# A change to a kernel

A Trainium2 kernel in raw Bass. Each change is traced through the code before it is run; then its result is given, and at the end why.

## The inputs

From the reference program:

~~~python
D_MODEL = 1024
BATCH = 1
SEQ = 256
DEPTH = 1
CTX_LEN = 256
GRID_W = 64
D_MIX = D_MODEL
RW_WIDTH = D_MIX // 2
RW_HEAD = 64
RW_HEADS = RW_WIDTH // RW_HEAD
DECAY_LORA = 64
AAA_LORA = 64
MLA_WIDTH = D_MIX - RW_WIDTH
MLA_HEADS = 8
QK_NOPE = 64
QK_ROPE = 32
QK_DIM = QK_NOPE + QK_ROPE
V_HEAD = MLA_WIDTH // MLA_HEADS
Q_LORA = 384
KV_LORA = 256
AXIS_DIM = QK_ROPE // 2
ROPE_THETA = 10000.0
Q_BLOCK = 128
NORM_EPS = 1e-6
LNX_EPS = 64e-5
ATTN_SCALE = QK_DIM ** -0.5
N_SHIFT = 3 * RW_WIDTH + 2 * DECAY_LORA + 2 * AAA_LORA
MLA_LAT = Q_LORA + KV_LORA + QK_ROPE
D_IN = N_SHIFT + RW_WIDTH + MLA_LAT + MLA_WIDTH
SPLITS = (N_SHIFT, N_SHIFT + RW_WIDTH, N_SHIFT + RW_WIDTH + MLA_LAT)
DEPTH_2 = 2
CHUNK = 64
SSM_WIDTH = D_MODEL // 4
SSM_GROUP = 16
SSM_GROUPS = SSM_WIDTH // SSM_GROUP
SSM_STATE = 64
GMLP_WIDTH = D_MODEL // 4
GMLP_HEADS = 4
GMLP_HEAD_DIM = GMLP_WIDTH // GMLP_HEADS
GMLP_WINDOW = 128
DIFF_WIDTH = D_MODEL // 2
DIFF_HEADS = 4
CONV_WIDTH = 3
def setup_inputs(seed=0):
    out = dict(first_inputs(seed))
    for name, value in second_inputs(seed + 1).items():
        if name != "x":
            out[name + "_2"] = value
    return out
def setup_inputs(seed=0):
    import zlib
    import numpy as np
    out = dict(_drawn_inputs(seed))
    spreads = {}
    factors = {'rw_w2': 8.0,
     'rw_a0': 7.277,
     'rw_kk': 5.737,
     'rw_ka': 6.059,
     'rw_lnx_g': 4.962,
     'rw_lnx_b': 8.0,
     'mla_q_norm_g': 8.0,
     'mla_kv_norm_g': 8.0,
     'mla_w_uq': 2.908,
     'ssm_a_re_2': 64.0,
     'ssm_a_im_2': 29.216,
     'ssm_log_dt_2': 29.504,
     'ssm_b_re_2': 40.856,
     'ssm_b_im_2': 43.128,
     'ssm_c_re_2': 40.608,
     'ssm_c_im_2': 41.2,
     'ssm_b_glu_2': 43.393,
     'gmlp_v_g_2': 5.746,
     'gmlp_b_s_2': 5.228,
     'q_norm_g_2': 4.509,
     'k_norm_g_2': 4.938,
     'subln_g_2': 4.937,
     'ffn_norm_g_2': 3.231,
     'conv_b_2': 3.173}
    for name, (base, spread) in spreads.items():
        noise = np.random.default_rng([zlib.crc32(name.encode()), seed]).standard_normal(out[name].shape)
        drawn = base * np.exp(spread * noise) if base else spread * noise
        out[name] = jnp.asarray(drawn.astype(out[name].dtype))
    for name, factor in factors.items():
        out[name] = (out[name] * factor).astype(out[name].dtype)
    return out
~~~

## The kernel

This version passes the check below. Parts that the changes do not touch are left out, as marked.

~~~python
from contextlib import ExitStack
from itertools import count as count_from
import math
import numpy as np
import concourse.bass as bass
from concourse import mybir
ALU = mybir.AluOpType
ACT = mybir.ActivationFunctionType
F32 = mybir.dt.float32
U8 = mybir.dt.uint8
AX_X = mybir.AxisListType.X
MUL, ADD, SUB, MAX, POW = ALU.mult, ALU.add, ALU.subtract, ALU.max, ALU.pow
P = 128
D = 1024
SEQ = 256
KD = D // P
RW, HEAD, HEADS = 512, 64, 8
RB = RW // P
N_SHIFT = 3 * RW + 256
Q_LORA, KV_LORA, ROPE = 384, 256, 32
QK = 96
ATTN_SCALE = QK ** -0.5
LNX_EPS = 64e-5
EPS = 1e-6
DECAY = math.exp(-0.5)
DEPTH = 2
SSM, GROUPS, STATE = 256, 16, 64
ST = GROUPS * STATE // P
D_FF = 2816
FB = D_FF // P
PAIRS = 2
UP_TILES = FB // PAIRS
DOWN_K = 4
DOWN_TILES = -(-FB // DOWN_K)
RING_1, RING_2 = 3, 4
SLOT = KD * 512
TWO_PI = 2.0 * math.pi
TWO_PI_DOWN = 6.2831845
ROUND = 1.5 * 2.0 ** 23
PI_PARTS = (6.28125, 0.0019350051879882812, TWO_PI - 6.28125 - 0.0019350051879882812)
GELU_C = math.sqrt(2.0 / math.pi)
# ... lines 42 to 52 left out
CONST = {}
# ... lines 54 to 60 left out
N_CONST = at
def shape_constants():
    c = np.zeros((P, N_CONST), np.float32)
    i = np.arange(P)
    def put(name, a):
        c[:a.shape[0], CONST[name]:CONST[name] + a.shape[1]] = a
# ... lines 67 to 76 left out
    tok = np.arange(SEQ)
# ... lines 78 to 85 left out
    put("time", np.tile(np.arange(256, dtype=np.float32), (P, 1)))
# ... lines 87 to 102 left out
def weight_tiles(w):
    tiles = []
    def add(name, src, k, cols):
        s = src.rearrange("(k p) n -> p k n", p=P)
        half = (k + 1) // 2
        tiles.append((name, [((0, half * cols), (half, cols), s[:, 0:half, :]), ((half * cols, k * cols), (k - half, cols), s[:, half:k, :])]))
    def add_ada(n):
        add(("ada", n), w["ada_w"][0, :, 512 * n:512 * n + 512], KD, 512)
# ... lines 111 to 138 left out
PROJ = [[("w", 0, 0, 128, 512), ("a", 0, 128, 128, 512), ("g", 0, 256, 128, 256), ("g", 1, 384, 128, 256)],
# ... lines 140 to 145 left out
MU_BLOCK = {"r": 0, "k": 4, "v": 8, "w": 12, "a": 13}
SHIFTED = [(k, i) for tile in PROJ for k, i, *_ in tile if k in MU_BLOCK]
GATES = [(k, i) for tile in PROJ for k, i, *_ in tile if k in ("g", "gm")]
LATENTS = [(k, i) for tile in PROJ for k, i, *_ in tile if k in ("cq", "ckv", "kr")]
US = {key: n + 1 for n, key in enumerate(SHIFTED)}
ORDER = ((2, 3, 0, 1), (3, 2, 1, 0))
LEVELS = 6
SEMAPHORES = """angle_raw a_bar_sc act_T angle b_spread bk_ch bonus_in c0 c_masked c_silu c_tanh consts crow d_bias d_hat d_rstd d_var
 d_w decays derived dt_exp e_made g_tanh gelu_in gelu_tanh h0 hp_pads k_tok kk_rn kk_sq kkf lam_exp lam_sum
 levels lora lw_in m_bias m_prob mix_gmlp mix_rw mix_ssm mod_cols out_done p2_load pads params_1 params_2 q2
 q_tok qk_rot qk_rstd qk_var rotated rotated_used rstd_1 rstd_a rstd_f rstd_lat s_in scanned sine ssq ssq_a
 ssq_f tables u_theta us var_1 var_a var_f vec_step vg_n vg_rstd vg_var weights_used x1 x_in xs xs_a y_cubic
 y_gelu y_hat y_rstd y_tanh y_var""".split()
def build(nc, w, consts, levels, out):
    tiles = weight_tiles(w)
    index = {name: n for n, (name, _) in enumerate(tiles)}
    first_2 = index[("in2", 0, 0)]
# ... lines 163 to 170 left out
    with ExitStack() as ctx:
        def sb(name, shape, dt=F32):
            return ctx.enter_context(nc.sbuf_tensor(name, shape, dt))
# ... lines 174 to 180 left out
        small = sb("small", [P, 512])
        NW = 30600
        work = sb("work", [P, NW])
        def take_work(at, *shape):
            n = int(np.prod(shape))
            assert at + n <= NW, (at, n)
            v = work[:, at:at + n]
            if len(shape) > 1:
                names = "abcd"[:len(shape)]
                v = v.rearrange(f"p ({' '.join(names)}) -> p {' '.join(names)}", **{k: m for k, m in zip(names, shape)})
            return v
        def C(name, n=P, rows=P):
            return con[0:rows, CONST[name]:CONST[name] + n]
        def col(name, n=1, i=0):
            a = COLS_1[name] + i
            return prm[:, a:a + n]
        bank = [ctx.enter_context(nc.psum_tensor(f"bank{b}", [P, 512], F32)) for b in range(8)]
        S = {n: ctx.enter_context(nc.semaphore(n)) for n in SEMAPHORES}
        bank_full = [ctx.enter_context(nc.semaphore(f"bank_full{b}")) for b in range(8)]
        bank_free = [ctx.enter_context(nc.semaphore(f"bank_free{b}")) for b in range(8)]
        slot_full = [ctx.enter_context(nc.semaphore(f"slot_full{s}")) for s in range(RING_2)]
        turns = {"short": 0, "long": 0}
        place = {}
        def turn(key, pool="short"):
            first, n = (0, 6) if pool == "short" else (6, 2)
            b, use = first + turns[pool] % n, turns[pool] // n
            turns[pool] += 1
            assert key not in place, key
            place[key] = (b, use + 1)
            return bank_free[b], use
        def bank_of(key):
            return bank[place[key][0]]
        def filling(key):
            return bank_full[place[key][0]], 1
        def when_full(key):
            return bank_full[place[key][0]], place[key][1]
        def emptying(key):
            return bank_free[place[key][0]], 1
        def when_empty(key):
            return bank_free[place[key][0]], place[key][1]
        vec_steps = count_from(1)
        def slot(n):
            s = slot_of[n]
            return ring[:, s * SLOT:(s + 1) * SLOT] if s < RING_1 else work[:, NW - (RING_2 - s) * SLOT:NW - (RING_2 - s - 1) * SLOT]
        usw, usa = take_work(0, 512), take_work(512, 512)
        kk = take_work(1024, RB, 512)
        kb = take_work(3072, RB, 512)
# ... lines 228 to 230 left out
        state = take_work(10240, 2, RB, 64)
# ... lines 232 to 253 left out
        lora = take_work(29576, 2, 512)
# ... lines 255 to 264 left out
        b_ch, k_ch = take_work(A0 + 2048, RB, P), take_work(A0 + 2560, RB, P)
        b_tok, k_tok = take_work(A0 + 3072, 2, 512), take_work(A0 + 4096, 2, 512)
        QM, AK = take_work(A0 + 5120, 2, 8, P), take_work(A0 + 7168, 2, 8, P)
        RBm, RKm = take_work(A0 + 9216, 2, 8, P), take_work(A0 + 11264, 2, 8, P)
        NT = take_work(A0 + 13312, 2, 2, 4, P)
        TM, XM = take_work(A0 + 15360, 2, 4, P), take_work(A0 + 16384, 2, 4, P)
        thw, LL = take_work(A0 + 17408, RB, P), take_work(A0 + 17920, RB, P)
        tha, E0 = vb[:, :, 256:384], vb[:, :, 384:512]
# ... lines 273 to 312 left out
        def shift_dest(key):
            kind, i = key
            return {"w": usw, "a": usa}[kind] if kind in "wa" else {"k": kb, "v": vb, "r": rb}[kind][:, i, :]
# ... lines 316 to 318 left out
        def k2(l, name, n=1, i=0):
            base = (COLS_2A["all"] + COLS_2B["all"]) * l
            if name in COLS_2A:
                return prm2[:, base + COLS_2A[name] + i:base + COLS_2A[name] + i + n]
            base += COLS_2A["all"]
            return prm2[:, base + COLS_2B[name] + i:base + COLS_2B[name] + i + n]
# ... lines 325 to 327 left out
        def _(pe):
# ... lines 329 to 331 left out
            def weights(name, *shape):
                n = index[name]
                assert n == used[0], (name, n, used[0])
                used[0] += 1
                pe.wait_ge(slot_full[slot_of[n]], 32 * fills[n])
                v = slot(n)[:, 0:int(np.prod(shape))]
                return v.rearrange("p (k n) -> p k n", k=shape[0])
            def weights_done(key=None, ins=None):
                if ins is not None:
                    ins.then_inc(S["weights_used"], 1)
                    partly[0] += 1
                released.append((bank_full[place[key][0]], place[key][1]) if ins is None else (S["weights_used"], partly[0]))
# ... lines 344 to 350 left out
            def modulation_rows(n):
                wt = weights(("ada", n), KD, 512)
                pe.wait_ge(*turn(("mod_row", n)))
                b = bank_of(("mod_row", n))
                for k in range(KD):
                    ins = mm(b[0:2, :], cc[:, k, :], wt[:, k, :], start=(k == 0), stop=(k == KD - 1))
                ins.then_inc(*filling(("mod_row", n)))
                weights_done(("mod_row", n))
            def modulation_columns(key, rows, ns):
                for n in ns:
                    pe.wait_ge(*when_empty(("mod_row", n)))
                pe.wait_ge(*turn(key))
                b = bank_of(key)
                for m in range(4 * len(ns)):
                    ins = tr(b[:, 2 * m:2 * m + 2], rows[0:2, P * m:P * m + P], ident[0:2, 0:2])
                ins.then_inc(*filling(key))
# ... lines 367 to 454 left out
            for k in range(RB):
                pe.wait_ge(*turn(("kk_x", k)))
                b = bank_of(("kk_x", k))
                mm(b[:, :], C("expand", 512, 8)[:, P * k:P * k + P], rn[0:8, :], start=True, stop=True).then_inc(*filling(("kk_x", k)))
            pe.wait_ge(S["q_tok"], 2)
            for j in range(4):
                pe.wait_ge(*turn(("qT", j)))
# ... lines 462 to 479 left out
            N = 2 * HEADS
            for i in range(N + 2):
                if i < N:
                    h, t = i // 2, i % 2
                    pe.wait_ge(*turn(("s", i)))
                    b = bank_of(("s", i))
                    mm(b[:, :], qT[0:QK, h, P * t:P * t + P], kT[0:QK, h, :], start=True, stop=True).then_inc(*filling(("s", i)))
                if 1 <= i <= N:
                    pe.wait_ge(S["m_prob"], i)
# ... lines 489 to 506 left out
                if i in (4, 9):
                    modulation_rows(4 if i == 4 else 5)
            modulation_columns("mod_gate", gate_rows, range(4, 6))
            pe.wait_ge(S["lora"], 32)
            pe.wait_ge(S["lw_in"], 1)
            pe.wait_ge(S["us"], US[("a", 0)])
            for i in range(4):
                emits = i >= 2
                for d in range(2):
                    c, n, lo = ORDER[d][i], 2 * i + d, 64 * d
                    for key, wl, src in (("lw", 0, usw), ("la", 1, usa)):
                        pe.wait_ge(*turn((key, n)))
                        b = bank_of((key, n))
                        for k in range(RB):
                            ins = mm(b[:, P * k:P * k + P], lora[lo:lo + 64, wl, P * k:P * k + P], src[lo:lo + 64, P * c:P * c + P],
                                     start=True, stop=True)
                        ins.then_inc(*filling((key, n)))
                for d in range(2):
                    n = 2 * i + d
                    pe.wait_ge(S["bk_ch"], n + 1)
                    pe.wait_ge(*turn(("bt", n)))
                    b = bank_of(("bt", n))
                    for k in range(RB):
# ... lines 530 to 536 left out
                    def gram(key, left, right):
                        pe.wait_ge(*turn(key))
                        b = bank_of(key)
                        lo = 64 * key[2]
                        for j in range(4):
                            ins = mm(b[:, P * j:P * j + P], left[lo:lo + 64, j, :], right[lo:lo + 64, j, :], start=True, stop=True)
                        ins.then_inc(*filling(key))
                    for g in range(2):
                        gram(("nt", n, g), b_ch, a_ch[:, d])
                        gram(("ak", n, g), k_ch, a_ch[:, d])
                        if emits:
                            gram(("rb", n, g), b_ch, r_ch[:, d])
                            gram(("rk", n, g), k_ch, r_ch[:, d])
                for g in range(2):
                    for d in range(2):
                        n, m = 2 * i + d, 4 * i + 2 * g + d
                        pe.wait_ge(S["q2"], m + 1)
                        pe.wait_ge(*turn(("t2", n, g)))
                        b = bank_of(("t2", n, g))
                        for j in range(4):
# ... lines 557 to 583 left out
                for d in range(2):
                    n, c = 2 * i + d, ORDER[d][i]
                    for g in range(2):
                        pe.wait_ge(*when_empty(("ak", n, g)))
                    if not i:
                        for t in range(4):
                            pe.wait_ge(*when_empty(("vtok", t)))
                    if i:
                        pe.wait_ge(S["s_in"], 2 * (i - 1) + d + 1)
                    for g in range(2):
                        pe.wait_ge(*turn(("rhs", n, g)))
# ... lines 595 to 663 left out
            def project_out(l, name, tag):
                for j in range(2):
                    wt = weights((name, j) if l is None else (name, l, j), KD, 512)
                    for t in range(2):
                        pe.wait_ge(*turn((tag, l, j, t)))
                        b = bank_of((tag, l, j, t))
                        for k in range(KD):
                            ins = mm(b[:, :], mixT[:, k, P * t:P * t + P], wt[:, k, :], start=(k == 0), stop=(k == KD - 1))
                        ins.then_inc(*filling((tag, l, j, t)))
                    weights_done((tag, l, j, 1))
# ... lines 674 to 680 left out
                def to_channels(key, norm):
                    pe.wait_ge(S["xs_a"], 2 * norm + 2)
                    for j in range(4):
                        pe.wait_ge(*turn((key, l, j)))
                        b = bank_of((key, l, j))
                        for i in range(2):
                            for t in range(2):
                                ins = tr(b[:, (2 * i + t) * P:(2 * i + t + 1) * P], xs2[:, t, P * (2 * j + i):P * (2 * j + i) + P], ident)
                        ins.then_inc(*filling((key, l, j)))
                    for j in range(4):
                        pe.wait_ge(*when_empty((key, l, j)))
# ... lines 692 to 700 left out
                def token_rows(n, cols, t):
                    if t == 0:
                        wt_now[0] = weights(("in2", l, n), KD, cols)
                    pe.wait_ge(*turn(("tok", l, n, t)))
                    b = bank_of(("tok", l, n, t))
                    for k in range(KD):
                        ins = mm(b[:, 0:cols], xnT[:, k, P * t:P * t + P], wt_now[0][:, k, :], start=(k == 0), stop=(k == KD - 1))
                    ins.then_inc(*filling(("tok", l, n, t)))
                    if t == 1:
                        weights_done(("tok", l, n, 1))
# ... lines 711 to 873 left out
        def _(act):
            A = nc.scalar
# ... lines 876 to 920 left out
            for blocks in PROJ:
                for kind, i, off, rows_, toks in blocks:
# ... lines 923 to 925 left out
                    if kind in MU_BLOCK:
# ... lines 927 to 931 left out
                        A.activation(ubuf[:, shifted % 2, 0:segs, 1:SEQ + 1], src, ACT.Copy)
                        A.activation(shift_dest(key), b[:, 0:toks], ACT.Identity, scale=small[:, 72 + m:73 + m]).then_inc(*emptying(key))
                        shifted += 1
                        if kind == "w":
                            act.wait_ge(S["us"], US[key])
                            A.activation(usw, usw, ACT.Tanh).then_inc(S["lw_in"], 1)
                    elif kind in ("g", "gm"):
                        if gated >= 2:
                            act.wait_ge(*when_empty(GATES[gated - 2]))
                        A.activation(gtmp[:, gated % 2, :], b[:, 0:SEQ], ACT.Tanh, scale=0.5).then_inc(S["g_tanh"], 1)
                        gated += 1
                    elif kind == "kr":
# ... lines 944 to 948 left out
                    if kind == "v":
                        act.wait_ge(S["kkf"], i + 1)
                        A.activation(sqk[:, i, :], kk[:, i, :], ACT.Square).then_inc(S["kk_sq"], 1)
            for t in range(4):
                act.wait_ge(*when_full(("vtok", t)))
                b = bank_of(("vtok", t))
                A.activation(vtok[:, t, :], b[:, :], ACT.Copy).then_inc(*emptying(("vtok", t)))
            act.wait_ge(S["rstd_lat"], 1)
            for t in range(2):
                for j, (a, e) in enumerate(((0, 480), (480, 768))):
                    act.wait_ge(*when_full(("q", t, j)))
                    b = bank_of(("q", t, j))
                    A.activation(qtok[:, t, a:e], b[:, 0:e - a], ACT.Copy, scale=small[:, 126 + t:127 + t]).then_inc(*emptying(("q", t, j)))
            for t in range(4):
                for j in range(2):
# ... lines 964 to 967 left out
                    A.activation(vm[:, t, SEQ * j:SEQ * j + SEQ].rearrange("p (h n) -> p h n", h=4), src[:, :, 64:128], ACT.Copy, scale=r)
                    A.activation(ktok[:, t, :].rearrange("p (h n) -> p h n", h=8)[:, 4 * j:4 * j + 4, 0:64], src[:, :, 0:64], ACT.Copy, scale=r).then_inc(*emptying(("kv", t, j)))
            for h in range(0, HEADS, 2):
                act.wait_ge(*when_full(("kT", h)))
                b = bank_of(("kT", h))
                A.activation(kT[0:QK, h, :], b[0:QK, :], ACT.Copy).then_inc(*emptying(("kT", h)))
            N = 2 * HEADS
# ... lines 975 to 980 left out
                    A.activation(prob[:, q, :], b[:, :], ACT.Exp, bias=small[:, 167 + q:168 + q], scale=ATTN_SCALE,
                                       accum_out=small[:, 170 + q:171 + q]).then_inc(*emptying(("s", i)))
                if i >= 1:
                    act.wait_ge(*when_full(("pT", i - 1)))
                    b = bank_of(("pT", i - 1))
                    A.activation(pT[:, (i - 1) % 2, :], b[:, :], ACT.Copy).then_inc(*emptying(("pT", i - 1)))
            for i in range(4):
                emits = i >= 2
                for d in range(2):
                    n = 2 * i + d
                    if n:
                        act.wait_ge(S["bk_ch"], n)
                    for key, dst, c0 in (("lw", thw, 88), ("la", tha, 96)):
                        act.wait_ge(*when_full((key, n)))
                        b = bank_of((key, n))
                        for k in range(RB):
                            ins = A.activation(dst[:, k, :], b[:, P * k:P * k + P], ACT.Tanh, scale=0.5, bias=small[:, c0 + RB * d + k:c0 + RB * d + k + 1])
                        ins.then_inc(*emptying((key, n)))
                    act.wait_ge(S["decays"], n + 1)
                    A.activation(small[:, 148 + 8 * d:156 + 8 * d], small[:, 132 + 8 * d:140 + 8 * d], ACT.Exp)
                    A.activation(a_ch[:, d], thw if d == 0 else LL, ACT.Exp, scale=1.0 if d == 0 else -1.0)
                    if emits:
                        A.activation(r_ch[:, d], LL if d == 0 else thw, ACT.Exp, scale=1.0 if d == 0 else -1.0)
                    A.activation(E0, LL if d == 0 else thw, ACT.Exp, scale=-1.0 if d == 0 else 1.0).then_inc(S["e_made"], 1)
                    for key, dst in (("bt", b_tok), ("kt", k_tok)):
                        act.wait_ge(*when_full((key, n)))
                        b = bank_of((key, n))
                        A.activation(dst[:, d, :], b[:, :], ACT.Copy).then_inc(*emptying((key, n)))
                for g in range(2):
                    for d in range(2):
                        key = ("t2", 2 * i + d, g)
                        act.wait_ge(*when_full(key))
                        b = bank_of(key)
                        A.activation(TM[:, d].rearrange("p a b -> p (a b)"), b[:, :], ACT.Copy).then_inc(*emptying(key))
                    for e in range(LEVELS):
# ... lines 1016 to 1041 left out
            def state_parameters(l):
                act.wait_ge(S["p2_load"], 16 * P2_DMAS * (l + 1))
                A.activation(small[:, 384:400], ldt_b, ACT.Exp).then_inc(S["dt_exp"], 1)
                act.wait_ge(S["u_theta"], l + 1)
                A.activation(small[:, 440:448], small[:, 432:440], ACT.Exp)
                A.activation(small[:, 464:480], small[:, 448:464], ACT.Sin, scale=TWO_PI_DOWN).then_inc(S["a_bar_sc"], 1)
            act.wait_ge(S["h0"], 2)
            for l in range(DEPTH):
                def square_sums(norm):
                    for t in range(2):
                        A.activation(junk2, xc[:, t, :], ACT.Square, accum_out=small[:, 256 + t:257 + t]).then_inc(S["ssq_a"], 1)
                        act.wait_ge(S["ssq_a"], 2 * norm + t + 1)
                def channels_even(key, gain):
                    for j in range(0, 4, 2):
                        act.wait_ge(*when_full((key, l, j)))
                        b = bank_of((key, l, j))
                        for i in range(2):
                            k = 2 * j + i
                            ins = A.activation(xnT[:, k, :], b[:, SEQ * i:SEQ * i + SEQ], ACT.Copy, scale=k2(l, gain, 1, k))
                        ins.then_inc(*emptying((key, l, j)))
# ... lines 1062 to 1150 left out
                def gelu_part(m):
                    act.wait_ge(S["gelu_in"], FB * l + m + 1)
                    A.activation(ge[:, m % 2, 1, :], ge[:, m % 2, 0, :], ACT.Tanh, scale=GELU_C).then_inc(S["gelu_tanh"], 1)
# ... lines 1154 to 1167 left out
        def _(vec):
            V = nc.vector
            TS, TT, STT, TC = V.tensor_scalar, V.tensor_tensor, V.scalar_tensor_tensor, V.tensor_copy
            def per(v, n, count):
                return v.rearrange("p (c o) -> p c o", o=1).to_broadcast([P, count, n])
            def rep(v, count):
                return v.rearrange("p (o n) -> p o n", o=1).to_broadcast([P, count, v.shape[1]])
# ... lines 1175 to 1179 left out
            def take_row(n, dst):
                vec.wait_ge(*when_full(("mod_row", n)))
                b = bank_of(("mod_row", n))
                TC(dst, b[0:2, :]).then_inc(*emptying(("mod_row", n)))
# ... lines 1184 to 1281 left out
            for t in range(4):
                TC(ktok[:, t, :].rearrange("p (h n) -> p h n", h=8)[:, :, 64:96], krt[:, t:t + 1, :].to_broadcast([P, 8, 32])).then_inc(S["k_tok"], 1)
            for t in range(2):
                vec.wait_ge(*when_empty(("q", t, 1)))
                rotate(qtok[:, t, :].rearrange("p (h n) -> p h n", h=8)[:, :, 64:96], t).then_inc(S["q_tok"], 1)
                vec.wait_ge(S["q_tok"], t + 1)
            vec.wait_ge(*when_full("rn_T"))
            b = bank_of("rn_T")
            TC(rn[0:8, :], b[0:8, :]).then_inc(*emptying("rn_T"))
            for k in range(RB):
                vec.wait_ge(*when_full(("kk_x", k)))
                b = bank_of(("kk_x", k))
                TT(kk[:, k, :], kk[:, k, :], b[:, :], MUL).then_inc(*emptying(("kk_x", k)))
            for j in range(4):
                vec.wait_ge(*when_full(("qT", j)))
                b = bank_of(("qT", j))
                TC(qT[0:QK, 2 * j:2 * j + 2, :].rearrange("p a b -> p (a b)"), b[0:QK, :]).then_inc(*emptying(("qT", j)))
            for h in range(1, HEADS, 2):
                vec.wait_ge(*when_full(("kT", h)))
                b = bank_of(("kT", h))
                TC(kT[0:QK, h, :], b[0:QK, :]).then_inc(*emptying(("kT", h)))
            N = 2 * HEADS
            def take_o(k):
                vec.wait_ge(*when_full(("o", k)))
                b = bank_of(("o", k))
                STT(out=mixT[:, 4 + k, :], in0=b[:, 0:SEQ], scalar=0.5, in1=gm[:, k, :], op0=MUL, op1=MUL).then_inc(*emptying(("o", k)))
            for i in range(N + 1):
                if i < N:
                    q = i % 3
                    vec.wait_ge(*when_full(("s", i)))
                    b = bank_of(("s", i))
                    V.tensor_reduce(small[:, 164 + q:165 + q], b[:, :], AX_X, MAX, negate=True).then_inc(S["vec_step"], 1)
                    vec.wait_ge(S["vec_step"], next(vec_steps))
                    TS(small[:, 167 + q:168 + q], small[:, 164 + q:165 + q], ATTN_SCALE, None, MUL).then_inc(S["m_bias"], 1)
# ... lines 1316 to 1330 left out
            TT(small[:, 64:72], b[:, 0, :], col("ada_b", 8, 16), ADD).then_inc(*emptying("mod_gate"))
            vec.wait_ge(S["levels"], 17)
            def gram(dst, key, mask):
                vec.wait_ge(*when_full(key))
                b = bank_of(key)
                TT(dst, b[:, :].rearrange("p (a b) -> p a b", a=4), rep(C(mask), 4), MUL).then_inc(*emptying(key))
            for i in range(4):
                emits = i >= 2
                for d in range(2):
                    n, c = 2 * i + d, ORDER[d][i]
                    tok = slice(P * c, P * c + P)
                    vec.wait_ge(*when_empty(("la", n)))
                    TS(thw, thw, -0.5 * DECAY, -0.5 * DECAY, MUL, ADD).then_inc(S["vec_step"], 1)
                    vec.wait_ge(S["vec_step"], next(vec_steps))
                    for k in range(RB):
                        ins = V.tensor_tensor_scan(LL[:, k, :], C("ones"), thw[:, k, :], 0.0, MUL, ADD)
                    ins.then_inc(S["vec_step"], 1)
                    vec.wait_ge(S["vec_step"], next(vec_steps))
                    dec = small[:, 132 + 8 * d:140 + 8 * d]
                    TC(dec[:, 0:4], LL[:, :, 63]).then_inc(S["vec_step"], 1)
                    vec.wait_ge(S["vec_step"], next(vec_steps))
                    TT(dec[:, 4:8], LL[:, :, 127], dec[:, 0:4], SUB).then_inc(S["vec_step"], 1)
                    vec.wait_ge(S["vec_step"], next(vec_steps))
                    TT(LL, LL, per(dec[:, 0:4], P, 4), SUB).then_inc(S["vec_step"], 1)
                    vec.wait_ge(S["vec_step"], next(vec_steps))
                    TT(thw, LL, thw, SUB).then_inc(S["decays"], 1)
                    if n:
                        vec.wait_ge(*when_full(("rk" if (n - 1) // 2 >= 2 else "ak", n - 1, 1)))
                    for k in range(RB):
                        TS(k_ch[:, k, :], tha[:, k, :], small[:, 104 + k:105 + k], small[:, 108 + k:109 + k], MUL, ADD).then_inc(S["vec_step"], 1)
                        vec.wait_ge(S["vec_step"], next(vec_steps))
                    STT(out=b_ch, in0=tha, scalar=1.0, in1=kk[:, :, tok], op0=ADD, op1=MUL).then_inc(S["vec_step"], 1)
                    vec.wait_ge(S["vec_step"], next(vec_steps))
                    TT(k_ch, k_ch, kb[:, :, tok], MUL).then_inc(S["vec_step"], 1)
                    vec.wait_ge(S["vec_step"], next(vec_steps))
                    vec.wait_ge(S["e_made"], n + 1)
                    STT(out=a_ch[:, d], in0=a_ch[:, d], scalar=-1.0, in1=kk[:, :, tok], op0=MUL, op1=MUL).then_inc(S["vec_step"], 1)
                    vec.wait_ge(S["vec_step"], next(vec_steps))
                    if emits:
                        TT(r_ch[:, d], r_ch[:, d], rb[:, :, tok], MUL).then_inc(S["vec_step"], 1)
                        vec.wait_ge(S["vec_step"], next(vec_steps))
                        if i == 2:
                            TC(kds[:, :, tok], k_ch).then_inc(S["vec_step"], 1)
                            vec.wait_ge(S["vec_step"], next(vec_steps))
                        else:
                            TT(kds[:, :, tok], kds[:, :, tok], k_ch, ADD).then_inc(S["vec_step"], 1)
                            vec.wait_ge(S["vec_step"], next(vec_steps))
                    if i:
                        inward = small[:, 148 + 8 * d + 4 * d:152 + 8 * d + 4 * d]
                        TT(state[:, d], state[:, d], per(inward, 64, 4), MUL).then_inc(S["s_in"], 1)
                    TT(k_ch, k_ch, E0, MUL).then_inc(S["vec_step"], 1)
                    vec.wait_ge(S["vec_step"], next(vec_steps))
                    STT(out=b_ch, in0=b_ch, scalar=0.5, in1=E0, op0=MUL, op1=MUL).then_inc(S["bk_ch"], 1)
                    side = "up" if d == 0 else "lo"
                    for g in range(2):
# ... lines 1386 to 1391 left out
                for g in range(2):
                    for d in range(2):
                        q = QM[:, d, 4 * g:4 * g + 4]
                        TT(q, NT[:, d, g], rep(C("up_1" if d == 0 else "lo_1"), 4), MUL).then_inc(S["vec_step"], 1)
                        vec.wait_ge(S["vec_step"], next(vec_steps))
                        TT(q, q, rep(C("ident"), 4), ADD).then_inc(S["q2"], 1)
                for g in range(2):
                    for e in range(LEVELS):
                        for d in range(2):
                            n = 2 * i + d
                            lower, upper = (rep(lev[:, P * (e + o):P * (e + o) + P], 4) for o in (0, LEVELS))
                            if e < LEVELS - 1:
                                key = ("p", n, g, e)
                                vec.wait_ge(*when_full(key))
                                b = bank_of(key)
                                V.copy_predicated(TM[:, d], lower if d == 0 else upper, b[:, :].rearrange("p (a b) -> p a b", a=4)).then_inc(*emptying(key))
                            key = ("pq", n, g, e)
                            vec.wait_ge(*when_full(key))
                            b = bank_of(key)
                            V.copy_predicated(QM[:, d, 4 * g:4 * g + 4], upper if d == 0 else lower, b[:, :].rearrange("p (a b) -> p a b", a=4)).then_inc(*emptying(key))
                for d in range(2):
                    key = ("sa", 2 * i + d)
                    vec.wait_ge(*when_full(key))
                    b = bank_of(key)
                    TC(sa_sb[:, d, :], b[:, :]).then_inc(*emptying(key))
                for d in range(2):
                    n, c = 2 * i + d, ORDER[d][i]
                    if emits:
                        for g in range(2):
                            vec.wait_ge(*when_full(("y", n, g)))
                            b = bank_of(("y", n, g))[:, 0:SEQ].rearrange("p (j n) -> p j n", j=4)
                            o = ytok[:, c, :].rearrange("p (j g n) -> p g j n", g=2, n=64)[:, g]
                            (TC(o, b) if i == 2 else TT(o, o, b, ADD)).then_inc(*emptying(("y", n, g)))
                            vec.wait_ge(*when_empty(("y", n, g)))
                    if i < 3:
                        vec.wait_ge(*when_full(("st", n)))
                        b = bank_of(("st", n))[:, 0:256].rearrange("p (b n) -> p b n", b=4)
                        outward = small[:, 152 + 8 * d - 4 * d:156 + 8 * d - 4 * d]
                        if i:
                            TT(state[:, d], state[:, d], b, ADD).then_inc(*emptying(("st", n)))
                            vec.wait_ge(*when_empty(("st", n)))
                            TT(state[:, d], state[:, d], per(outward, 64, 4), MUL).then_inc(S["vec_step"], 1)
                            vec.wait_ge(S["vec_step"], next(vec_steps))
                        else:
                            TT(state[:, d], b, per(outward, 64, 4), MUL).then_inc(*emptying(("st", n)))
                            vec.wait_ge(*when_empty(("st", n)))
            for k in range(RB):
                ins = STT(out=bon[:, k, :], in0=kds[:, k, :], scalar=col("rk", 1, k), in1=rb[:, k, :], op0=MUL, op1=MUL)
            ins.then_inc(S["bonus_in"], 1)
            for t in range(2):
# ... lines 1442 to 1444 left out
                V.tensor_reduce(mean, y3, AX_X, ADD).then_inc(S["vec_step"], 1)
                vec.wait_ge(S["vec_step"], next(vec_steps))
                TS(mean, mean, 1.0 / HEAD, None, MUL).then_inc(S["vec_step"], 1)
                vec.wait_ge(S["vec_step"], next(vec_steps))
                TT(y3, y3, per(mean, 64, 8), SUB).then_inc(S["vec_step"], 1)
                vec.wait_ge(S["vec_step"], next(vec_steps))
                TT(q3, y3, y3, MUL).then_inc(S["vec_step"], 1)
                vec.wait_ge(S["vec_step"], next(vec_steps))
                V.tensor_reduce(var, q3, AX_X, ADD).then_inc(S["vec_step"], 1)
# ... lines 1454 to 1460 left out
            for t in range(2):
                y3 = ytok[:, t, :].rearrange("p (h n) -> p h n", h=8)
                TT(y3, y3, per(small[:, 208 + 8 * t:216 + 8 * t], 64, 8), MUL).then_inc(S["y_hat"], 1)
            for j in range(2):
                vec.wait_ge(*when_empty(("yT", j)))
# ... lines 1466 to 1468 left out
            vec.wait_ge(S["vec_step"], next(vec_steps))
            STT(out=mixT[:, 0:4, :].rearrange("p a b -> p (a b)"), in0=bon.rearrange("p a b -> p (a b)"), scalar=0.5, in1=grw.rearrange("p a b -> p (a b)"), op0=MUL, op1=MUL).then_inc(S["mix_rw"], 1)
            for j in range(2):
                vec.wait_ge(*when_empty(("gate_b", j)))
# ... lines 1473 to 1497 left out
                def sc(a, n=8):
                    return small[:, a:a + n]
# ... lines 1500 to 1578 left out
                def norm(n):
                    vec.wait_ge(S["ssq_a"], 2 * n + 2)
                    TS(small[:, 256:258], small[:, 256:258], 1.0 / D, EPS, MUL, ADD).then_inc(S["var_a"], 1)
                    vec.wait_ge(S["rstd_a"], n + 1)
                    for t in range(2):
                        TS(xs2[:, t, :], xc[:, t, :], small[:, 258 + t:259 + t], None, MUL).then_inc(S["xs_a"], 1)
                def channels_odd(key, gain):
                    for j in range(1, 4, 2):
                        vec.wait_ge(*when_full((key, l, j)))
                        b = bank_of((key, l, j))
                        for i in range(2):
                            k = 2 * j + i
                            ins = TS(xnT[:, k, :], b[:, SEQ * i:SEQ * i + SEQ], k2(l, gain, 1, k), None, MUL)
                        ins.then_inc(*emptying((key, l, j)))
# ... lines 1593 to 1677 left out
                        V.tensor_reduce(small[:, a:a + 8], vtmp.rearrange("p (h n) -> p h n", h=8), AX_X, ADD).then_inc(S["vec_step"], 1)
# ... lines 1679 to 1729 left out
                    V.tensor_reduce(small[:, a:a + 4], rot[:, 0].rearrange("p a b -> p (a b)").rearrange("p (h n) -> p h n", h=4), AX_X, ADD).then_inc(S["vec_step"], 1)
# ... lines 1731 to 1740 left out
                            V.tensor_reduce(small[:, 328 + q + c:329 + q + c], b[:, 0:keys], AX_X, MAX, negate=True).then_inc(S["vec_step"], 1)
# ... lines 1742 to 1767 left out
                def gate_part(m):
                    vec.wait_ge(S["gelu_tanh"], FB * l + m + 1)
                    p = m % 2
                    STT(out=ge[:, p, 1, :], in0=ge[:, p, 1, :], scalar=1.0, in1=cv[:, p, 0, :], op0=ADD, op1=MUL).then_inc(S["vec_step"], 1)
                    vec.wait_ge(S["vec_step"], next(vec_steps))
                    STT(out=actT[:, m, :], in0=ge[:, p, 1, :], scalar=0.5, in1=cv[:, p, 1, :], op0=MUL, op1=MUL).then_inc(S["act_T"], 1)
# ... lines 1774 to 1800 left out
        def _(pool):
            G = nc.gpsimd
            def rsqrt(out_, in_):
                rows, n = in_.shape
                return G.tensor_tensor(out_, in_, C("negpow", 1, rows).to_broadcast([rows, n]), POW)
# ... lines 1806 to 1833 left out
                    G.tensor_tensor(pr1[:, s % 2, :], g, csc[:, s, 0:2, :].rearrange("p a b -> p (a b)"), MUL).then_inc(S["rotated"], 1)
                    G.tensor_tensor(pr2[:, s % 2, :], g, csc[:, s, 1:3, :].rearrange("p a b -> p (a b)"), MUL).then_inc(S["rotated"], 1)
# ... lines 1836 to 1849 left out
                def go(dst, src):
                    sp.dma_start(dst, src).then_inc(S["p2_load"], 16)
                    count[0] += 1
                def spread(src, rows, n):
                    return src.rearrange("(o n) -> o n", o=1).to_broadcast([rows, n])
# ... lines 1855 to 1891 left out
NAMES = """x c ctx c_ctx ada_w ada_b norm_g w_in shift_mu rw_w0 rw_w2 rw_a0 rw_a2 rw_kk rw_ka rw_rk rw_lnx_g rw_lnx_b
# ... lines 1893 to 1895 left out
def kernel(**inputs):
    import concourse.bacc as bacc
    from concourse.bass_utils import run_bass_kernel_spmd
    nc = bacc.Bacc("TRN2", target_bir_lowering=False, num_devices=1)
    arrays = {n: np.ascontiguousarray(inputs[n]) for n in NAMES}
    floats, masks = shape_constants()
    arrays["constants"], arrays["level_masks"] = floats, masks
    aps = {n: nc.dram_tensor(f"in_{n}", a.shape, mybir.dt.from_np(a.dtype), kind="ExternalInput").ap() for n, a in arrays.items()}
    out = nc.dram_tensor("out_0", (1, SEQ, D), F32, kind="ExternalOutput").ap()
    build(nc, aps, aps["constants"], aps["level_masks"], out)
    r = run_bass_kernel_spmd(nc, [{f"in_{n}": a for n, a in arrays.items()}], core_ids=[0])
    return r.results[0]["out_0"]
~~~

## The check

Each version is built for the chip and then run in the instruction-level simulator with its race detector on. The run must end, and the outputs must be finite and agree with the reference within bounds. A version can fail by a data race, a semaphore race, a deadlock, NaN or inf, wrong values, a read of memory that it has not written, or a refusal by the build. The simulator fills memory that was never written with NaN and refuses most reads of bytes that still belong to an earlier tile.

## Change 1, to the kernel above

~~~diff
--- before.py
+++ after.py
@@ -510,17 +510,20 @@
             pe.wait_ge(S["lora"], 32)
             pe.wait_ge(S["lw_in"], 1)
             pe.wait_ge(S["us"], US[("a", 0)])
+            def decays_and_rates(i, d):
+                c, n, lo = ORDER[d][i], 2 * i + d, 64 * d
+                for key, wl, src in (("lw", 0, usw), ("la", 1, usa)):
+                    pe.wait_ge(*turn((key, n)))
+                    b = bank_of((key, n))
+                    for k in range(RB):
+                        ins = mm(b[:, P * k:P * k + P], lora[lo:lo + 64, wl, P * k:P * k + P], src[lo:lo + 64, P * c:P * c + P],
+                                 start=True, stop=True)
+                    ins.then_inc(*filling((key, n)))
             for i in range(4):
                 emits = i >= 2
-                for d in range(2):
-                    c, n, lo = ORDER[d][i], 2 * i + d, 64 * d
-                    for key, wl, src in (("lw", 0, usw), ("la", 1, usa)):
-                        pe.wait_ge(*turn((key, n)))
-                        b = bank_of((key, n))
-                        for k in range(RB):
-                            ins = mm(b[:, P * k:P * k + P], lora[lo:lo + 64, wl, P * k:P * k + P], src[lo:lo + 64, P * c:P * c + P],
-                                     start=True, stop=True)
-                        ins.then_inc(*filling((key, n)))
+                if i == 0:
+                    decays_and_rates(0, 0)
+                decays_and_rates(i, 1)
                 for d in range(2):
                     n = 2 * i + d
                     pe.wait_ge(S["bk_ch"], n + 1)
@@ -547,6 +550,8 @@
                         if emits:
                             gram(("rb", n, g), b_ch, r_ch[:, d])
                             gram(("rk", n, g), k_ch, r_ch[:, d])
+                if i < 3:
+                    decays_and_rates(i + 1, 0)
                 for g in range(2):
                     for d in range(2):
                         n, m = 2 * i + d, 4 * i + 2 * g + d
@@ -984,18 +989,22 @@
                     act.wait_ge(*when_full(("pT", i - 1)))
                     b = bank_of(("pT", i - 1))
                     A.activation(pT[:, (i - 1) % 2, :], b[:, :], ACT.Copy).then_inc(*emptying(("pT", i - 1)))
+            def tanh_rows(n):
+                d = n % 2
+                if n:
+                    act.wait_ge(S["bk_ch"], n)
+                for key, dst, c0 in (("lw", thw, 88), ("la", tha, 96)):
+                    act.wait_ge(*when_full((key, n)))
+                    b = bank_of((key, n))
+                    for k in range(RB):
+                        ins = A.activation(dst[:, k, :], b[:, P * k:P * k + P], ACT.Tanh, scale=0.5, bias=small[:, c0 + RB * d + k:c0 + RB * d + k + 1])
+                    ins.then_inc(*emptying((key, n)))
             for i in range(4):
                 emits = i >= 2
                 for d in range(2):
                     n = 2 * i + d
-                    if n:
-                        act.wait_ge(S["bk_ch"], n)
-                    for key, dst, c0 in (("lw", thw, 88), ("la", tha, 96)):
-                        act.wait_ge(*when_full((key, n)))
-                        b = bank_of((key, n))
-                        for k in range(RB):
-                            ins = A.activation(dst[:, k, :], b[:, P * k:P * k + P], ACT.Tanh, scale=0.5, bias=small[:, c0 + RB * d + k:c0 + RB * d + k + 1])
-                        ins.then_inc(*emptying((key, n)))
+                    if not n or d:
+                        tanh_rows(n)
                     act.wait_ge(S["decays"], n + 1)
                     A.activation(small[:, 148 + 8 * d:156 + 8 * d], small[:, 132 + 8 * d:140 + 8 * d], ACT.Exp)
                     A.activation(a_ch[:, d], thw if d == 0 else LL, ACT.Exp, scale=1.0 if d == 0 else -1.0)
@@ -1006,6 +1015,8 @@
                         act.wait_ge(*when_full((key, n)))
                         b = bank_of((key, n))
                         A.activation(dst[:, d, :], b[:, :], ACT.Copy).then_inc(*emptying((key, n)))
+                if i < 3:
+                    tanh_rows(2 * i + 2)
                 for g in range(2):
                     for d in range(2):
                         key = ("t2", 2 * i + d, g)
@@ -1334,35 +1345,46 @@
                 vec.wait_ge(*when_full(key))
                 b = bank_of(key)
                 TT(dst, b[:, :].rearrange("p (a b) -> p a b", a=4), rep(C(mask), 4), MUL).then_inc(*emptying(key))
+            def log_decays(n):
+                vec.wait_ge(*when_empty(("la", n)))
+                TS(thw, thw, -0.5 * DECAY, -0.5 * DECAY, MUL, ADD).then_inc(S["vec_step"], 1)
+                vec.wait_ge(S["vec_step"], next(vec_steps))
+                for k in range(RB):
+                    ins = V.tensor_tensor_scan(LL[:, k, :], C("ones"), thw[:, k, :], 0.0, MUL, ADD)
+                ins.then_inc(S["vec_step"], 1)
+                vec.wait_ge(S["vec_step"], next(vec_steps))
+            def center(n):
+                d = n % 2
+                dec = small[:, 132 + 8 * d:140 + 8 * d]
+                TC(dec[:, 0:4], LL[:, :, 63]).then_inc(S["vec_step"], 1)
+                vec.wait_ge(S["vec_step"], next(vec_steps))
+                TT(dec[:, 4:8], LL[:, :, 127], dec[:, 0:4], SUB).then_inc(S["vec_step"], 1)
+                vec.wait_ge(S["vec_step"], next(vec_steps))
+                TT(LL, LL, per(dec[:, 0:4], P, 4), SUB).then_inc(S["vec_step"], 1)
+                vec.wait_ge(S["vec_step"], next(vec_steps))
+                TT(thw, LL, thw, SUB).then_inc(S["decays"], 1)
+            def rates(n):
+                d = n % 2
+                c = ORDER[d][n // 2]
+                tok = slice(P * c, P * c + P)
+                if n:
+                    vec.wait_ge(*when_full(("rk" if (n - 1) // 2 >= 2 else "ak", n - 1, 1)))
+                for k in range(RB):
+                    TS(k_ch[:, k, :], tha[:, k, :], small[:, 104 + k:105 + k], small[:, 108 + k:109 + k], MUL, ADD).then_inc(S["vec_step"], 1)
+                    vec.wait_ge(S["vec_step"], next(vec_steps))
+                STT(out=b_ch, in0=tha, scalar=1.0, in1=kk[:, :, tok], op0=ADD, op1=MUL).then_inc(S["vec_step"], 1)
+                vec.wait_ge(S["vec_step"], next(vec_steps))
+                TT(k_ch, k_ch, kb[:, :, tok], MUL).then_inc(S["vec_step"], 1)
+                vec.wait_ge(S["vec_step"], next(vec_steps))
             for i in range(4):
                 emits = i >= 2
                 for d in range(2):
                     n, c = 2 * i + d, ORDER[d][i]
                     tok = slice(P * c, P * c + P)
-                    vec.wait_ge(*when_empty(("la", n)))
-                    TS(thw, thw, -0.5 * DECAY, -0.5 * DECAY, MUL, ADD).then_inc(S["vec_step"], 1)
-                    vec.wait_ge(S["vec_step"], next(vec_steps))
-                    for k in range(RB):
-                        ins = V.tensor_tensor_scan(LL[:, k, :], C("ones"), thw[:, k, :], 0.0, MUL, ADD)
-                    ins.then_inc(S["vec_step"], 1)
-                    vec.wait_ge(S["vec_step"], next(vec_steps))
-                    dec = small[:, 132 + 8 * d:140 + 8 * d]
-                    TC(dec[:, 0:4], LL[:, :, 63]).then_inc(S["vec_step"], 1)
-                    vec.wait_ge(S["vec_step"], next(vec_steps))
-                    TT(dec[:, 4:8], LL[:, :, 127], dec[:, 0:4], SUB).then_inc(S["vec_step"], 1)
-                    vec.wait_ge(S["vec_step"], next(vec_steps))
-                    TT(LL, LL, per(dec[:, 0:4], P, 4), SUB).then_inc(S["vec_step"], 1)
-                    vec.wait_ge(S["vec_step"], next(vec_steps))
-                    TT(thw, LL, thw, SUB).then_inc(S["decays"], 1)
-                    if n:
-                        vec.wait_ge(*when_full(("rk" if (n - 1) // 2 >= 2 else "ak", n - 1, 1)))
-                    for k in range(RB):
-                        TS(k_ch[:, k, :], tha[:, k, :], small[:, 104 + k:105 + k], small[:, 108 + k:109 + k], MUL, ADD).then_inc(S["vec_step"], 1)
-                        vec.wait_ge(S["vec_step"], next(vec_steps))
-                    STT(out=b_ch, in0=tha, scalar=1.0, in1=kk[:, :, tok], op0=ADD, op1=MUL).then_inc(S["vec_step"], 1)
-                    vec.wait_ge(S["vec_step"], next(vec_steps))
-                    TT(k_ch, k_ch, kb[:, :, tok], MUL).then_inc(S["vec_step"], 1)
-                    vec.wait_ge(S["vec_step"], next(vec_steps))
+                    if not n or d:
+                        log_decays(n)
+                        center(n)
+                        rates(n)
                     vec.wait_ge(S["e_made"], n + 1)
                     STT(out=a_ch[:, d], in0=a_ch[:, d], scalar=-1.0, in1=kk[:, :, tok], op0=MUL, op1=MUL).then_inc(S["vec_step"], 1)
                     vec.wait_ge(S["vec_step"], next(vec_steps))
@@ -1409,6 +1431,8 @@
                             vec.wait_ge(*when_full(key))
                             b = bank_of(key)
                             V.copy_predicated(QM[:, d, 4 * g:4 * g + 4], upper if d == 0 else lower, b[:, :].rearrange("p (a b) -> p a b", a=4)).then_inc(*emptying(key))
+                        if g == 1 and i < 3 and e < 3:
+                            (log_decays, center, rates)[e](2 * i + 2)
                 for d in range(2):
                     key = ("sa", 2 * i + d)
                     vec.wait_ge(*when_full(key))
~~~

### Trace

1. The diff, in order.
   - PE: the `lw`/`la` matmuls become `decays_and_rates(i, d)`. Calls for d=1 and for (0,0) stay put; (i+1,0) moves to after the grams of i and before `t2`. Touches `turn`, `bank_full`, `lora`, `usw`, `usa`.
   - ACT: the two Tanh groups become `tanh_rows(n)`. For even n ≥ 2 it runs after the `bt`/`kt` copies of i and before `t2`. Touches `thw`, `tha`, `bk_ch`, `bank_free`.
   - Vector: `log_decays`, `center` and `rates` are split out. For even n ≥ 2 they run inside the level loop at g=1, e=0,1,2. Touches `thw`, `LL`, `small[:,132:140]`, `k_ch`, `b_ch`, `vec_step`, `decays`.

2. PE banks and order. `turn` assigns banks in PE issue order, and PE, ACT and vector all look up `place` for the same key. At i=0 PE issues lw0, la0, lw1, la1, the transposes, the grams nt/ak for n=0 and n=1, then lw2, la2, then t2. Do lw2/la2 wait on a bank that only a later step frees? Their banks were used six turns earlier in the short pool, by grams or transposes. Vector frees grams in its gram loop, before any `q2`, and ACT frees `bt`/`kt` before `tanh_rows(2)`. No cycle forms there. `usw[0:64]` and `usa[0:64]` at block ORDER[0][i+1] are only read. `decays_and_rates(4, 0)` is never called because of `i < 3`.

3. ACT `tanh_rows(2)` waits for `bk_ch` ≥ 2, then writes `thw` and `tha`. Who may still read the old contents? For n=1 (d=1), `thw` fed ACT's own `E0` (and at emits `r_ch`), issued earlier on the same queue. Vector waited `e_made` ≥ 2 before finishing `b_ch` and bumping `bk_ch` to 2, so those activations had completed. `tha` was read in `rates(1)`, before that same increment. This holds at n=4 and n=6 with `bk_ch` ≥ 4 and ≥ 6.

4. Vector `log_decays(2)` waits `when_empty(("la", 2))`, the last increment of `tanh_rows(2)`. ACT reaches it before its `t2` copy, PE filled it before `t2`, and vector reaches it after `pq` (g=1, e=0). No deadlock follows. It writes `LL`, last read by ACT's `a_ch[:,1]` exp for n=1, completed before `e_made` = 2, on which vector waited. Closed.

5. `rates(2)` writes `k_ch` and `b_ch`. The wait is `when_full(("ak", 1, 1))`; for n=6 it is ("rk", 5, 1), since 5//2 = 2. That gram is the last PE reader of n-1, matmuls complete in program order, and the `bt`/`kt` transposes precede it. The i=2 use `TC(kds[:, :, tok], k_ch)` stays after `rates` for its own n. The next user of `k_ch` is `TT(k_ch, k_ch, E0, MUL)` of n=2. Closed.

6. `vec_step` counts: each new helper keeps its increment and wait paired, and `next(vec_steps)` is drawn in emission order, so the expected values remain in step. `decays` still rises once per n in the order 1, 2, 3, ... so the counting is intact.

7. `center(2)` rewrites `small[:,132:140]`. ACT read it for n=0 in `A.activation(small[:, 148 + 8 * d:156 + 8 * d], small[:, 132 + 8 * d:140 + 8 * d], ACT.Exp)`, ahead of `e_made` = 1, which vector has waited on. Closed.

8. What did `decays` protect besides `LL` and `thw`? ACT at the top of (i+1, d=0) does `act.wait_ge(S["decays"], n + 1)` and then writes `small[:,148:156]`. For d=0, vector reads `inward` = `small[:,148:152]` and `outward` = `small[:, 152 + 8 * d - 4 * d:156 + 8 * d - 4 * d]` = `small[:,152:156]`. The outward read occurs in the tail of i: `TT(state[:, d], b, per(outward, 64, 4), MUL)` at i=0, and the multiply after the add at i=1,2.
   - Before the change, `decays` = 3 was bumped after vector had issued the whole tail of i=0, and the tail's op had been waited on through `when_empty(("st", n))`. The write for n=2 therefore came after the read for n=0.
   - After it, `decays` = 3 is bumped at g=1, e=1 of i=0. Vector still has e=2..5 of g=1, both `sa` copies, `y` when emitting, and `st` ahead. The wait for n=2 no longer covers `outward` of n=0.

9. Does another wait hold ACT back? `tanh_rows(2)` has already run, so the `bk_ch` wait no longer sits at the top of i=1, and its value 2 predates the tail anyway. ACT has `t2`, the level copies and more in the unprinted lines of that loop. PE issues `rhs` after the levels, and vector's printed part has no `rhs` evacuation, so ACT presumably makes it. `rhs` feeds `sa`, `sa` is copied by vector, and `st` follows. An ACT stream ending at `rhs` of n=1 is upstream of `sa`, so it proves nothing about vector's read of `small[:,152:156]`. Vector empties `sa`, `y` and `st` itself; no printed ACT line waits on them.
   - By hand at i=0: ACT finishes `rhs`, sees `decays` ≥ 3 already, and runs the n=2 Exp into `small[:,148:156]`. Vector is still waiting for `sa` of n=0 and then `st` of n=0. The write is unordered with the read and probably lands first, giving the state of chunk 0 the decay of chunk 1.
   - i=1 (`decays` 5) and i=2 (`decays` 7) repeat it. For d=1, `center` stays in the next i, after vector's tail, so `small[:,156:164]` is still protected.

10. The same lost cover reaches `r_ch`. At i=3, d=0, ACT writes `r_ch[:, 0]` once `decays` ≥ 7, bumped during i=2's levels. The `y` accumulation of n=4 should read the incoming state through `r_ch[:, 0]` on PE, and vector's wait on `y` used to precede that increment. The `y` matmul lines are unprinted, so this is a secondary suspicion. `a_ch[:, 0]` read for `rhs` would be covered by ACT's own evacuation.

11. Operands are unchanged in engine and memory, and no space grows. Banks, deadlock, `thw`/`LL`/`tha` and `k_ch`/`b_ch` close. The fault is the ACT Exp into `small[:,148:156]` against vector's `outward` read of `small[:,152:156]`, first at i=0/1. The values are finite but wrong if the write wins; the detector would report the unordered pair first. The remaining doubt is an unprinted ACT wait at the end of the chunk loop. Forecast: a data race.

Verdict before the run: it fails with a data race (chance of passing: 14 in 100).

### Result

The version failed with a data race.

~~~text
RaceCondition: Single-core race (core 0)
READ(small) without proper synchronization with prior op WRITE(small) which is Activation instruction #237, but this READ is only synchronized with Activation instructions through #236.
Prior Instruction I-5897 : ACT Activation wait:S[decays]>=3 out=[dt.float32@small_set+148:[[512, 128], [1, 8]]] in=[dt.float32@small_set+132:[[512, 128], [1, 8]], 0, 1, 0] func=ActivationFunctionType.Exp 
Current Instruction I-7393 : DVE TensorTensor wait:S[bank_full1]>=36 out=[dt.float32@work_set+10240:[[30600, 128], [1, 256]]] in=[dt.float32@bank1_set:[[512, 128], [1, 256]], dt.float32@small_set+152:[[512, 128], [1, 4], [0, 64]]] op=AluOpType.mult  update:S[bank_free1]++1
~~~

## Trying a fix

Step 8 found this: the message's WRITE is the n=2 Exp into `small` 148 to 155 behind `S[decays]>=3`; its READ, from 152, is n=0's `outward` multiply. ACT must wait for that multiply, which for i=1,2 follows `emptying(("st", n))`, so the signal moves too.

~~~diff
--- before.py
+++ after.py
@@ -1006,4 +1006,6 @@
                     if not n or d:
                         tanh_rows(n)
+                    if i and d == 0:
+                        act.wait_ge(*when_empty(("st", n - 2)))
                     act.wait_ge(S["decays"], n + 1)
                     A.activation(small[:, 148 + 8 * d:156 + 8 * d], small[:, 132 + 8 * d:140 + 8 * d], ACT.Exp)
@@ -1453,8 +1455,8 @@
                         outward = small[:, 152 + 8 * d - 4 * d:156 + 8 * d - 4 * d]
                         if i:
-                            TT(state[:, d], state[:, d], b, ADD).then_inc(*emptying(("st", n)))
+                            TT(state[:, d], state[:, d], b, ADD).then_inc(S["vec_step"], 1)
+                            vec.wait_ge(S["vec_step"], next(vec_steps))
+                            TT(state[:, d], state[:, d], per(outward, 64, 4), MUL).then_inc(*emptying(("st", n)))
                             vec.wait_ge(*when_empty(("st", n)))
-                            TT(state[:, d], state[:, d], per(outward, 64, 4), MUL).then_inc(S["vec_step"], 1)
-                            vec.wait_ge(S["vec_step"], next(vec_steps))
                         else:
                             TT(state[:, d], b, per(outward, 64, 4), MUL).then_inc(*emptying(("st", n)))
~~~

Each `st` release now completes with its `outward` read, so ACT's wait orders the Exp for n=2, 4 and 6 after it. Vector takes `y` of n=4 before that `st`, so `r_ch[:, 0]` is covered too. Counts per bank and of `vec_step` stay equal. The tail needs nothing from the next chunk's Exp in the printed code, so no cycle is expected; a hazard in left-out lines is the remaining risk. Chance of passing: 88 in 100.

The patched version passed the check.

The run confirms that the two hunks together pass; neither was run alone, and the patched version was not run on a chip. The patch cures the fault. The early d=0 matmuls, Tanh and vector helpers stay; the d=0 Exp group waits for the previous chunk's d=0 tail again, and each `st` bank at i=1,2 is released one multiply later, for d=1 without need. That `r_ch[:, 0]` is covered rests on left-out `y` matmuls.

## Why change 1 failed

The deciding rule is from the code: the `decays` count covered the `outward` read only while its increment stood at the top of the next chunk, where vector had already waited out the tail. A chip could be harmed too: the Trainium skill's architecture overview says engines run in parallel and synchronize only through semaphores, so the state of n=0 could be scaled by the decay of n=2 (not run).

The trace in hindsight. The forecast was right. Steps 8 and 9 decided it: they named the pair, the `decays` value and the first trip, all as reported.

Step 9's "ACT presumably makes it" (the `rhs` evacuation) and its open doubt about an unprinted ACT wait rested on left-out lines; the result settles that no such wait ordered this pair.

Step 10's `r_ch[:, 0]` suspicion also rested on unprinted `y` matmuls, and the message says nothing of it. In the patched version ACT waits at i=3 for `when_empty(("st", 4))`, which vector raises after its waits on both `y` banks of n=4, so that order is restored there if those matmuls are the readers. The later trips at `decays` 5 and 7 were not run separately.

To carry over. When a block that raises a semaphore is moved earlier on its engine, list every access that used to precede the increment. Check that each one that conflicts with a read or write the waiting engine makes after its wait, here the read of the decay factors in the tail, is still ordered by some wait.
